# A change to a kernel

A Trainium2 kernel in raw Bass. Each change is traced through the code before it is run; then its result is given, and at the end why.

## The inputs

From the reference program:

~~~python
D_MODEL = 1024
BATCH = 1
SEQ = 256
DEPTH = 1
HEAD_DIM = 64
N_HEADS_NA = 8
N_HEADS_DIL = 8
D_NA = N_HEADS_NA * HEAD_DIM
D_DIL = N_HEADS_DIL * HEAD_DIM
D_MIX = D_NA + D_DIL
GRID_W = 64
NA_ROWS_MAX = 8
NA_COLS = 16
DIL_CONFIGS = ((128, 1), (512, 4), (2048, 16))
Q_BLOCK = 128
PEER_HEADS = 8
PEER_NKEYS = 128
PEER_N = PEER_NKEYS * PEER_NKEYS
PEER_DKEY = 256
PEER_TOPK = 16
PEER_TOKEN_BLOCK = 128
EPS = 1e-6
DEPTH_2 = 2
D_MIX_2 = D_MODEL
GLA_HEADS = 4
GLA_DK = 64
GLA_DV = 128
GLA_WIDTH = GLA_HEADS * GLA_DV
GLA_KEY_WIDTH = GLA_HEADS * GLA_DK
GLA_GATE_RANK = 16
GLA_GATE_TEMP = 16.0
GLA_CHUNK = 64
MLA_HEADS = 4
MLA_NOPE = 128
MLA_ROPE = 64
MLA_QK = MLA_NOPE + MLA_ROPE
MLA_DV = 128
MLA_WIDTH = MLA_HEADS * MLA_DV
MLA_Q_RANK = 256
MLA_KV_RANK = 128
ROPE_THETA = 10000.0
IN_SPLITS = (GLA_KEY_WIDTH, GLA_KEY_WIDTH, GLA_WIDTH, GLA_GATE_RANK, GLA_WIDTH,
             MLA_Q_RANK, MLA_KV_RANK, MLA_ROPE, MLA_WIDTH)
D_IN = sum(IN_SPLITS)
def setup_inputs(seed=0):
    out = dict(first_inputs(seed))
    for name, value in second_inputs(seed + 1).items():
        if name != "x":
            out[name + "_2"] = value
    return out
def setup_inputs(seed=0):
    import zlib
    import numpy as np
    out = dict(_drawn_inputs(seed))
    spreads = {}
    factors = {'norm1_g': 2.939,
     'out_norm_na_g': 3.858,
     'out_norm_dil_g': 3.702,
     'b_gla_gate_2': 8.0,
     'gla_norm_g_2': 4.926,
     'mla_q_norm_g_2': 8.0,
     'mla_kv_norm_g_2': 8.0,
     'q_head_g_2': 8.0,
     'k_head_g_2': 8.0}
    for name, (base, spread) in spreads.items():
        noise = np.random.default_rng([zlib.crc32(name.encode()), seed]).standard_normal(out[name].shape)
        drawn = base * np.exp(spread * noise) if base else spread * noise
        out[name] = __import__('jax').numpy.asarray(drawn.astype(out[name].dtype))
    for name, factor in factors.items():
        out[name] = (out[name] * factor).astype(out[name].dtype)
    return out
~~~

## The kernel

This version passes the check below. Parts that the changes do not touch are left out, as marked.

~~~python
from contextlib import ExitStack
import numpy as np
import concourse.bass as bass
from concourse import mybir
ALU = mybir.AluOpType
ACT = mybir.ActivationFunctionType
F32 = mybir.dt.float32
BF16 = mybir.dt.bfloat16
U32 = mybir.dt.uint32
I32 = mybir.dt.int32
AX = mybir.AxisListType
P = 128
S = 256
NT = S // P
D = 1024
KD = D // P
# ... lines 17 to 26 left out
SLOTS = PH * TOPK
GROUP = 8
NG = NT * SLOTS // GROUP
DEEP = 8
# ... lines 31 to 74 left out
class Banks:
# ... lines 76 to 81 left out
    def plan(self, name, bank=None):
        if bank is None:
            bank, self.next = self.next, (self.next + 1) % self.width
        self.jobs[name] = (bank, self.uses[bank], self.base is not None)
# ... lines 86 to 133 left out
def router_schedule():
    return [("q0", 0, 0), ("q0", 0, 1), ("s0", 0), ("q0", 1, 0), ("q0", 1, 1), ("hT", 1), ("s0", 1), ("first", 1), ("pq", 1, 0), ("pq", 1, 1), ("sc", 0, 1), ("pq", 2, 0)]
def late_router():
    return [[("pq", 2, 1)], [("sc", 0, 2), ("sc", 1, 0), ("sc", 1, 1)], [("pq", 3, 0)], [("sc", 1, 2)],
            [("pq", 3, 1)], [("sc", 0, 3), ("sc", 1, 3)]]
def mla_schedule():
    return [("ms", 0), ("ms", 1), ("cT2", 0), ("mPT", 0), ("ms", 2), ("ms", 3), ("first half", 0, 0), ("mPT", 1), ("mPV", 0),
            ("first half", 1, 0), ("mPT", 2), ("mPV", 1), ("mPT", 3), ("mPV", 2), ("mPV", 3)]
def plan_banks():
# ... lines 143 to 149 left out
    for job in front_schedule():
# ... lines 151 to 172 left out
        elif kind in ("ada", "PT"):
            b.plan(job)
    for job in y_schedule():
# ... lines 176 to 185 left out
    for job in router_schedule():
# ... lines 187 to 195 left out
        for job in jobs:
# ... lines 197 to 231 left out
    for at, job in enumerate([("qnT", 0), ("knT", 0), ("qnT", 1), ("knT", 1), ("qrT",), ("krT",)]):
        b.plan(job, at)
    b.plan(("mg", 1), 0)
    for kind, *rest in mla_schedule():
# ... lines 236 to 242 left out
        elif kind == "first half":
# ... lines 244 to 253 left out
class Chain:
    def __init__(self, eng, sem):
        self.eng, self.sem, self.n, self.turn = eng, sem, 0, None
# ... lines 257 to 259 left out
    def wait(self):
        self.eng.wait_ge(self.sem, self.n if self.turn is None else self.turn * self.per + self.n)
# ... lines 262 to 269 left out
def program(nc, x, c, ada_w, ada_b, norm1_g, w_in, na_rpb, out_norm_na_g, out_norm_dil_g, w_out, norm2_g,
            peer_wq, peer_subkeys, peer_u, peer_v, final_g, positions_2, norm_g_2, w_in_2, w_gla_gate_up_2,
# ... lines 272 to 274 left out
    with ctx:
        def sb(name, shape, dt=F32):
            return ctx.enter_context(nc.sbuf_tensor(name, shape, dt))
        def sem(name):
            return ctx.enter_context(nc.semaphore(name))
        banks = plan_banks()
        psum = ctx.enter_context(nc.psum_tensor("bank", [P, 8, 512], F32))
        bank = [psum[:, i, :] for i in range(8)]
        wring = sb("wring", [P, 4, 4096])
        xrow = sb("xrow", [P, NT, D])
        hrow = sb("hrow", [P, NT, D])
        hT = sb("hT", [P, KD, S])
        modb = sb("modb", [P, 6, D])
        gains = sb("gains", [P, 3, D])
        R = sb("R", [P, 16384])
        vec_rows = sb("vec_rows", [24, P])
        vec = sb("vec", [P, 24])
        gain1 = sb("gain1", [P, KD])
        shift1 = sb("shift1", [P, KD])
        early = sb("early", [P, D])
        last_row = sb("last_row", [P, D])
        pT = sb("pT", [P, 2, 512])
        const = sb("const", [P, NCONST - NT * S])
        na_window = early[:, 0:512].rearrange("p (t s) -> p t s", t=NT)
        skrow = early[:, 512:768].rearrange("p (s d) -> p s d", s=2)
        skT = early[:, 768:1024].rearrange("p (s d) -> p s d", s=2)
        ids = sb("ids", [P, NT * SLOTS], U32)
        gates = sb("gates", [P, NT * SLOTS])
        rope = sb("rope", [P, NT, 2, ROPE // 2])
        small = sb("small", [P, 256])
        def region(at, *shape, dt=F32):
            n = int(np.prod(shape))
            v = R[:, at:at + n] if dt == F32 else R[:, at:at + n].bitcast(dt)
            names = "abcd"[:len(shape)]
            return v if len(shape) == 1 else v.rearrange(
                f"p ({' '.join(names)}) -> p {' '.join(names)}", **dict(zip(names[1:], shape[1:])))
        kept = ["ident", "segment", "same_chunk", "causal", "inv_freq", "iota"]
        at_const, where = 0, {}
        for name in kept:
            a, b = CONST[name]
            where[name] = const[:, at_const:at_const + b - a]
            at_const += b - a
        ident, segment, causal, inv_freq, iota = (where[n] for n in ("ident", "segment", "causal", "inv_freq", "iota"))
        same_chunk = where["same_chunk"].bitcast(U32)
        first_sums = region(0, 4, 2, 512)
        ada_sum = [modb[:, 0, 0:512], modb[:, 0, 512:1024], modb[:, 1, 512:1024]]
        junk1 = modb[:, 1, 0:512].bitcast(BF16)
        bias = region(0, NH, NT, S)
        qkT = region(8192, 16, S)
        vrow = region(12288, NT, D)
        na_raw = [hrow[:, :, :].rearrange("p a b -> p (a b)").rearrange("p (h s) -> p h s", h=8), region(14336, 8, S)]
        Tm = region(14336, 2, NT, S)
        Em = region(15360, 2, NT, S)
        junk = R[:, 15872:16384].bitcast(BF16)
        pqT = region(0, 16, S)
        scores = region(4096, PIECES, 4, NKEY)
        one_piece = region(8192, 4, NKEY)
        cand = region(8704, 2, TOPK * TOPK)
        hit = region(9216, 4, TOPK, TOPK)
        top_v = region(10240, 2, 2, TOPK)
        top_i = region(10304, 2, 2, TOPK, dt=U32)
        best_v = region(10368, 2, TOPK)
        best_j = region(10400, 2, TOPK, dt=U32)
        best_ab = region(10432, 2, 2, TOPK, dt=U32)
        picked = region(10496, 2, 2, TOPK)
        shifted = region(10560, 2, TOPK)
        third_queries = region(10592, KD, 512)
        ytmp = region(14688, 512)
        urow = wring[:, 0:2, :].rearrange("p a (b d) -> p (a b) d", d=D)
        vgat = wring[:, 2:4, :].rearrange("p a (b d) -> p (a b) d", d=D)
        third_rows = region(10592, 4, D)
        fourth_row = hT[:, :, :].rearrange("p a b -> p (a b)").rearrange("p (r d) -> p r d", d=D)
        second_u = [third_rows[:, s, :] for s in range(4)] + [modb[:, s, :] for s in range(4)]
        second_v = [region(0, 4, D)[:, s, :] for s in range(4)] + [fourth_row[:, s, :] for s in range(2)] + [early[:, :], last_row[:, :]]
        def second(n, b):
# ... lines 350 to 366 stand in the diff
        ones = gates[:, 0:P]
        M = modb[:, :, :].rearrange("p a b -> p (a b)")
        def mod_region(at, *shape):
            n = int(np.prod(shape))
            names = "abcd"[:len(shape)]
            return M[:, at:at + n].rearrange(
                f"p ({' '.join(names)}) -> p {' '.join(names)}", **dict(zip(names[1:], shape[1:])))
        gqT = mod_region(0, 2, S)
        gkT = mod_region(512, 2, S)
        log_a = mod_region(1024, 2, S)
        gtmp = mod_region(1536, 2, S)
        bcum = mod_region(2048, 2, S)
        eb = mod_region(2560, 2, S)
        ki = mod_region(3072, 2, S)
        ke = mod_region(3584, 2, S)
        aT = mod_region(4096, NT, GH, P)
        keR = mod_region(5120, NT, 2, P)
        up = pT[:, :, 384:512]
        lrT = mod_region(5632, 256)
        lr_row = small[:, 160:192].rearrange("p (t r) -> p t r", t=NT)
        gv = region(0, NT, 512)
        state = region(1024, 3, 2, GDV)
        crow = region(1792, NT, CW)
        cqT = region(2688, 3, S)
        qrow = region(3456, NT, MH, QK)
        kvrow = region(4992, NT, MH, NOPE + MDV)
        qrr = region(7040, NT, MH, ROPE)
        krr = region(7552, NT, MH, ROPE)
        qnT = region(8064, MH, S)
        knT = region(9088, MH, S)
        qrT = region(10112, 2, S)
        krT = region(10624, 2, S)
        mT = region(11136, 2, 384)
        mE = region(11904, 2, 384)
        mPT = pT[:, :, 0:384]
        silu_g = region(12672, NT, 512)
        silu_m = region(13696, NT, 512)
        wide = region(14720, 768)
        kpe = region(15488, NT, ROPE)
        kpr = region(15616, NT, ROPE)
        gains2 = gains[:, 1:3, :].rearrange("p a b -> p (a b)")
        g_in, g_gla, g_q, g_kv = gains2[:, 0:1024], gains2[:, 1024:1152], gains2[:, 1152:1408], gains2[:, 1408:1536]
        g_qh, g_kh = gains2[:, 1536:1728], gains2[:, 1728:1920]
        def col(a, n=1):
            return small[:, a:a + n]
        cT, csil = col(0, 8), col(8, 8)
        ss, rstd = col(16, 16), col(32, 16)
        accmin = col(48, 4)
        rsum = small[:, 56:88].rearrange("p (t h) -> p t h", t=NT)
        rinv = small[:, 88:104].rearrange("p (t h) -> p t h", t=NT)
        bgate = col(104, 2)
        posf = col(106, 2)
        posi = small[:, 108:110].bitcast(I32)
        a8 = small[:, 112:128].rearrange("p (b s) -> p b s", b=2)
        g8 = small[:, 128:144].rearrange("p (b s) -> p b s", b=2)
        w8 = small[:, 144:160].rearrange("p (b s) -> p b s", b=2)
        decay = small[:, 192:200].rearrange("p (a c) -> p a c", a=2)
        ssh, rstdh = col(200, 24), col(224, 24)
        eps = col(248)
        minus_half = col(249)
        gsum = small[:, 208:224]
        ssg = col(240, 8)
        w_landed = [sem(f"w_landed{i}") for i in range(4)]
        bank_full = [sem(f"bank_full{i}") for i in range(8)]
        bank_free = [sem(f"bank_free{i}") for i in range(8)]
        x_landed, c_landed, const_landed, gains_landed = sem("x_landed"), sem("c_landed"), sem("const_landed"), sem("gains_landed")
        ident_landed, vec_landed = sem("ident_landed"), sem("vec_landed")
        first_half_landed = [sem(f"first_half_landed{i}") for i in range(4)]
        hT_modulated = sem("hT_modulated")
        squares_ready = sem("squares_ready")
        inv_rms_ready = sem("inv_rms_ready")
        heads_ready = sem("heads_ready")
        adab_landed, rpb_landed, dil_landed, sk_landed = sem("adab_landed"), sem("rpb_landed"), sem("dil_landed"), sem("sk_landed")
        fing_landed, gains2_landed = sem("fing_landed"), sem("gains2_landed")
        act_step, dve_step, pool_step = sem("act_step"), sem("dve_step"), sem("pool_step")
        consts_set = sem("consts_set")
        zeros_set = sem("zeros_set")
        silu_ready = sem("silu_ready")
        ada_summed = sem("ada_summed")
        half_summed = sem("half_summed")
        ang_ready = sem("ang_ready")
        rope_ready = sem("rope_ready")
        rstd_ready = sem("rstd_ready")
        rows_ready = sem("rows_ready")
        masked_ready = sem("masked_ready")
        exp_ready = sem("exp_ready")
        pv_done = sem("pv_done")
        x_ready = sem("x_ready")
        softmax_shift = sem("softmax_shift")
        gate_exp = sem("gate_exp")
        ids_ready = sem("ids_ready")
        first_head_ready = sem("first_head_ready")
        tables_landed = sem("tables_landed")
# ... lines 460 to 465 stand in the diff
        diag_ready = sem("diag_ready")
        v_free = sem("v_free")
        exp_gate = sem("exp_gate")
        dve_to_act = sem("dve_to_act")
        dve_to_pe = sem("dve_to_pe")
        m_masked, m_exp, m_pv = sem("m_masked"), sem("m_exp"), sem("m_pv")
        gains2_used = sem("gains2_used")
        linear_out_ready = sem("linear_out_ready")
        waits_passed = sem("waits_passed")
        last_half_left = sem("last_half_left")
        out_done = sem("out_done")
        def claim(pe, job, l=None):
            b, n = banks.before(job, l)
            if l is not None or n > 0:
                pe.wait_ge(bank_free[b], n)
            return bank[b]
        def full(ins, job):
            ins.then_inc(bank_full[banks.jobs[job][0]], 1)
        def await_full(eng, job, l=None):
            b, n = banks.before(job, l)
            eng.wait_ge(bank_full[b], n + 1)
            return bank[b]
        def free(ins, job):
            ins.then_inc(bank_free[banks.jobs[job][0]], 1)
        def drained(eng, job, l=None):
            b, n = banks.before(job, l)
            eng.wait_ge(bank_free[b], n + 1)
        def wait_alone(eng):
            eng.sem_inc(waits_passed, 1)
        def quad(ap):
            return ap.rearrange("p (a b) -> p a b", a=4)
        def chunk_dram(w, l, a, b):
            return w[l, :, a:b].rearrange("(k p) n -> p k n", p=P)
        W1 = []
        for place, job in ([(i, ("ada", i)) for i in range(4)]
                           + [(0, ("qk", 0, 1)), (1, ("qk", 1, 1)), (2, ("ada", 4)), (3, ("v", 2, 1)), (0, ("qk", 3, 1)),
                              (1, ("ada", 5)), (2, ("ada", 6)), (3, ("qk", 4, 1)), (0, ("ada", 7)), (1, ("v", 5, 1)),
                              (2, ("ada", 8)), (3, ("ada", 9)), (0, ("y", 0, 1)), (1, ("y", 1, 1)), (2, ("ada", 10)),
                              (3, ("ada", 11)), (2, ("first", 1)), (3, ("pq", 1, 1))]):
            w = {"ada": ada_w, "qk": w_in, "v": w_in, "y": w_out, "first": peer_wq, "pq": peer_wq}[job[0]]
            chunk = {"ada": lambda: ADA[job[1]], "first": lambda: 0}.get(job[0], lambda: job[1])()
            W1.append((w, 512 * chunk, job, place))
        W1_PLACE = {job: place for _, _, job, place in W1}
        W1_TURN = {job: sum(e[3] == place for e in W1[:n]) + 1 for n, (_, _, job, place) in enumerate(W1)}
        W1_USES = [sum(e[3] == place for e in W1) for place in range(4)]
        CPL = 8
        def slot512(n):
            return wring[:, n, :].rearrange("p (k m) -> p k m", k=KD)
        def weights1(pe, job):
            pe.wait_ge(w_landed[W1_PLACE[job]], 16 * W1_TURN[job])
            return slot512(W1_PLACE[job])
        DMAS2 = [1, 2, 1, 2, 1, 1, 1, 1]
        def landed2(eng, n, l):
            s = n % 4
            per = 16 * (DMAS2[s] + DMAS2[s + 4])
            here = 16 * sum(DMAS2[j] for j in range(s, n + 1, 4))
            eng.wait_ge(w_landed[s], l * per + 16 * W1_USES[s] + here)
            return wring[:, s, :]
        LAST2 = [("gqk", 1), ("c", 1), ("gv", 1), ("ukv", 1, 1), ("gg", 1), ("mg", 1), ("y2", 0, 1), ("y2", 1, 1)]
        block = ctx.enter_context(nc.Block())
        @block.sync
        def _(sp):
            occupant = {}
            for n, (w, a, job, place) in enumerate(W1):
                if place in occupant:
                    before = occupant[place]
                    if before[0] == "ada":
                        sp.wait_ge(ada_summed, before[1] + 1)
                    else:
# ... lines 535 to 541 left out
                if job == ("first", 1):
# ... lines 543 to 557 left out
                    sp.dma_start(d[:, :, LR:LR + CW], chunk_dram(w_in_2, l, O_C, O_C + CW)).then_inc(s, 16)
                else:
                    w, a = {0: (w_in_2, 0), 2: (w_in_2, O_V), 4: (w_in_2, O_GG), 5: (w_in_2, O_MG),
                            6: (w_out_2, 0), 7: (w_out_2, 512)}[n]
                    sp.dma_start(dst.rearrange("p (k m) -> p k m", k=KD), chunk_dram(w, l, a, a + 512)).then_inc(s, 16)
            sp.wait_ge(u_free, NG * GROUP)
            sp.wait_ge(v_free, NG * GROUP - 6)
            for n in range(4):
                if n == 2:
                    await_full(sp, ("peer", NT - 1, 1))
                layer_chunk(n, 0)
            with sp.Fori(0, LAYERS - 1) as l:
                for n in range(4, CPL):
                    await_full(sp, LAST2[n - 4], l)
                    layer_chunk(n, l)
                for n in range(4):
                    await_full(sp, LAST2[n + 4], l)
                    layer_chunk(n, l + 1)
            for n in range(4, CPL):
                await_full(sp, LAST2[n - 4], LAYERS - 1)
                layer_chunk(n, LAYERS - 1)
            sp.wait_ge(x_ready, NT * (3 + LAYERS) - 1)
            sp.dma_start(out[0, 0:P, :], xrow[:, 0, :]).then_inc(out_done, 16)
            sp.wait_ge(last_half_left, 1)
            sp.dma_start(out[0, P:S, 0:512], xrow[:, 1, 0:512]).then_inc(out_done, 16)
            sp.wait_ge(x_ready, NT * (3 + LAYERS))
            sp.dma_start(out[0, P:S, 512:1024], xrow[:, 1, 512:1024]).then_inc(out_done, 16)
            sp.wait_ge(out_done, 48)
        @block.gpsimd
        def _(pool):
            chain = Chain(pool, pool_step)
            chain.step(pool.memset(minus_half, -0.5))
            chain.link(pool.memset(modb[:, 2:6, :].rearrange("p a b -> p (a b)"), 0.0))
            pool.dma_start(modb[0:1, 2:6, :].rearrange("p a b -> p (a b)"), ada_b[:, 2 * D:6 * D]).then_inc(adab_landed, 16)
            pool.wait_ge(ang_ready, 1)
            pool.wait_ge(rstd_ready, 1)
            for t in range(NT):
                for g in range(2):
                    drained(pool, ("xT", t, g))
            for r in range(ROWS):
                pb, qt = 64 * (1 - r % 2), r // 2
                for kr in range(ROWS):
                    src = bass.AP(na_rpb.tensor, (kr - r + 7) * RPB_C - 48, [[1, 64], [RPB_R * RPB_C, 8], [1, 64]])
                    pool.dma_start(na_raw[qt][pb:pb + 64, :, kr * GRID_W:(kr + 1) * GRID_W], src).then_inc(rpb_landed, 16)
            await_full(pool, ("v", 2, 0))
            pool.dma_start(bias[:, 8:16, :, :].rearrange("p h t s -> p (h t s)"), dil_bias_const).then_inc(dil_landed, 16)
            await_full(pool, ("PT", 0))
            pool.dma_start(gains[:, 0, :], final_g.partition_broadcast(P)).then_inc(fing_landed, 16)
            pool.dma_start(gains[:, 2, 0:512], out_norm_na_g[0].partition_broadcast(P)).then_inc(gains_landed, 16)
            pool.dma_start(gains[:, 2, 512:1024], out_norm_dil_g[0].partition_broadcast(P)).then_inc(gains_landed, 16)
            pool.dma_start(gains[:, 1, :], norm2_g[0].partition_broadcast(P)).then_inc(gains_landed, 16)
            pool.dma_start(skrow[:, :, :], peer_subkeys[0].rearrange("s n d -> n s d")).then_inc(sk_landed, 16)
            def load_gains(l):
                at = 0
                for g, n in ((norm_g_2, 1024), (gla_norm_g_2, 128), (mla_q_norm_g_2, 256), (mla_kv_norm_g_2, 128),
                             (q_head_g_2, QK), (k_head_g_2, QK)):
                    pool.dma_start(gains2[:, at:at + n], g[l].partition_broadcast(P)).then_inc(gains2_landed, 16)
                    at += n
                pool.dma_start(bgate, b_gla_gate_2[l].rearrange("(a p) -> p a", p=P), allow_slow_non_contiguous=True).then_inc(gains2_landed, 16)
                pool.dma_start(up[0:LR, :, :], w_gla_gate_up_2[l].rearrange("k (a m) -> k a m", a=2)).then_inc(gains2_landed, 16)
            def gather(dst, table, index, landed):
                wait_alone(pool)
                pool.indirect_dma_start(dst, None, table, bass.IndirectOffsetOnAxis(index, 0)).then_inc(landed, 16)
            def u_rows(n, s, first=False):
                if n == DEEP:
                    if s == 0:
                        await_full(pool, ("sc", 1, 3))
                elif not first:
                    pool.wait_ge(u_free, (n - (1 if n < DEEP else 2)) * GROUP + s + 1)
# ... lines 627 to 638 stand in the diff
                    if ahead == 1:
                        pool.wait_ge(first_head_ready, 2)
                    if ahead == 2:
                        pool.wait_ge(ids_ready, 1)
                    if ahead < NG and ahead % GPP == 0:
                        pool.wait_ge(ids_ready, ahead // GPP + 1)
                    for s in range(GROUP):
                        if ahead < NG:
                            u_rows(ahead, s)
                        v_rows(n, s)
            def inverse_rms(n, *norms):
                pool.wait_ge(squares_ready, n)
                wait_alone(pool)
                for sums, _, dim in norms:
                    chain.step(pool.tensor_scalar(sums, sums, 1.0 / dim, EPS, ALU.mult, ALU.add))
                chain.wait()
                wait_alone(pool)
                for sums, dst, _ in norms:
                    chain.step(pool.tensor_tensor(dst, sums, minus_half.to_broadcast([P, sums.shape[-1]]), ALU.pow))
                chain.wait()
                pool.sem_inc(inv_rms_ready, 1)
            for g in range(2):
                inverse_rms(g + 1, (ss[:, 2 * g:2 * g + 2], rstd[:, 2 * g:2 * g + 2], 512))
            for t in range(NT):
                inverse_rms(3 + t, (ss[:, t:t + 1], rstd[:, t:t + 1], D))
            pool.wait_ge(rows_ready, 4 * NT)
            load_gains(0)
            pool.wait_ge(first_head_ready, 1)
            for s in range(GROUP):
                if s % (GROUP // 2) == 0:
                    await_full(pool, ("y", s // (GROUP // 2), 1))
                u_rows(0, s, first=True)
            for k in range(PIECES):
                piece(k)
            inverse_rms(5, (ss[:, 1:2], rstd[:, 1:2], D))
            def layer(l, last=False):
                inverse_rms(l * 5 + 6, (ss[:, 5:6], rstd[:, 5:6], D))
                inverse_rms(l * 5 + 7, (ss[:, 6:8], rstd[:, 6:8], QR), (ss[:, 8:10], rstd[:, 8:10], KVR))
                inverse_rms(l * 5 + 8, (ssh[:, 0:16], rstdh[:, 0:16], QK))
                inverse_rms(l * 5 + 9, (ssg, ssg, GDV))
                if not last:
                    pool.wait_ge(gains2_used, l + 1)
                    load_gains(l + 1)
                    inverse_rms(l * 5 + 10, (ss[:, 4:5], rstd[:, 4:5], D))
            for l in range(LAYERS):
                layer(l, l == LAYERS - 1)
        @block.scalar
        def _(act):
            chain = Chain(act, act_step)
            act.dma_start(cT, c[0].rearrange("(k p) -> p k", p=P), allow_slow_non_contiguous=True).then_inc(c_landed, 16)
            a, b = CONST["ident"]
            act.dma_start(ident, shape_const[:, a:b]).then_inc(ident_landed, 16)
            act.dma_start(xrow[:, :, :], x[0].rearrange("(t p) d -> p t d", p=P)).then_inc(x_landed, 16)
            act.dma_start(vec_rows[0:16, :], ada_b[0, 0:2 * D].rearrange("(k p) -> k p", p=P)).then_inc(vec_landed, 16)
            act.dma_start(vec_rows[16:24, :], norm1_g[0].rearrange("(k p) -> k p", p=P)).then_inc(vec_landed, 16)
            def squares(srcs, cols, junk=junk1):
                for src, i in zip(srcs, cols):
                    w = int(np.prod(src.shape[1:]))
                    chain.link(act.activation(junk[:, 0:w], src, ACT.Square, accum_out=ss[:, i:i + 1]))
                act.sem_inc(squares_ready, 1)
            def rms(srcs, dim, cols, junk=junk1):
                for src, i in zip(srcs, cols):
                    w = int(np.prod(src.shape[1:]))
                    chain.link(act.activation(junk[:, 0:w], src, ACT.Square, accum_out=ss[:, i:i + 1]))
                a, b = cols[0], cols[-1] + 1
                chain.link(act.activation(ss[:, a:b], ss[:, a:b], ACT.Ln, scale=1.0 / dim, bias=eps))
                act.activation(rstd[:, a:b], ss[:, a:b], ACT.Exp, scale=-0.5).then_inc(rstd_ready, 1)
            act.wait_ge(c_landed, 16)
            act.activation(csil, cT, ACT.Silu).then_inc(silu_ready, 1)
# ... lines 708 to 712 left out
            rms([xrow[:, t, :] for t in range(NT)], D, [0, 1], junk)
# ... lines 714 to 768 left out
                    evac_v(h, job[2])
                elif kind == "ada":
                    ada_out(h)
                elif kind == "S":
                    act.wait_ge(masked_ready, h + 1)
                    if h >= 2:
                        await_full(act, ("PT", h - 2))
                    for qt in range(NT):
                        i = 2 * (h % 2) + qt
                        act.activation(Em[:, h % 2, qt, :], Tm[:, h % 2, qt, :], ACT.Exp, scale=-1.0,
                                       bias=accmin[:, i:i + 1], accum_out=rsum[:, qt, h:h + 1]).then_inc(exp_ready, 1)
                elif kind == "norm":
                    norm_heads(0)
                elif kind == "oT":
                    evac_oT(0)
            norm_heads(1)
            ada_out(10)
            evac_oT(1)
            def rows_to_psum(t):
                act.wait_ge(rows_ready, 3 * NT + t + 1)
                for half in range(2):
                    pb = claim(act, ("h", t, half))
                    full(act.activation(pb[:, :], hrow[:, t, half * 512:(half + 1) * 512], ACT.Copy), ("h", t, half))
            for t in range(NT):
                act.wait_ge(x_ready, t + 1)
                squares([xrow[:, t, :]], [t])
                if t == 0:
                    ada_out(11)
                    evac_T("hT", None, [0])
            def exponentials_of_gates(k):
                act.wait_ge(softmax_shift, k + 1)
                wait_alone(act)
                act.activation(shifted, shifted, ACT.Exp).then_inc(gate_exp, 1)
            def gelu(n, b):
                act.wait_ge(u_free, (n + 1) * GROUP)
                act.activation(g8[:, b, :], a8[:, b, :], ACT.Gelu).then_inc(gelu_ready, 1)
            def diagonals(n, b, first=False):
                act.wait_ge(weights_ready, n + 1)
                for s in range(GROUP):
                    if not first:
                        act.wait_ge(v_free, (n - 2) * GROUP + s + 1)
                    act.activation(diag[b][:, s, :], ident, ACT.Copy, scale=w8[:, b, s:s + 1]).then_inc(diag_ready, 1)
            def evac_scores(job):
                _, t, g = job
                pb = await_full(act, job)
                free(act.activation(scores[:, 4 * t + g, :, :].rearrange("p a b -> p (a b)"), pb[:, :], ACT.Copy), job)
            def evac_queries(job):
                pb = await_full(act, job)
                if job[0] == "first":
                    t = job[1]
                    free(act.activation(pqT[:, 0:4, t * P:(t + 1) * P], quad(pb[:, :]), ACT.Copy), job)
                else:
                    i = 4 * job[1] + 2 * job[2]
                    free(act.activation(pqT[:, i:i + 2, :].rearrange("p a b -> p (a b)"), pb[:, :], ACT.Copy), job)
            def evac_router(job):
                if job[0] == "sc":
                    evac_scores(job)
                else:
                    evac_queries(job)
            for job in router_schedule():
                if job[0] == "hT":
                    evac_T("hT", None, [1])
                elif job[0] == "q0":
                    if job[2] == 1:
                        h = job[1]
                        pb = await_full(act, ("q0", h))
                        free(act.activation(pqT[:, 2 * h:2 * h + 2, 0:P], pb[:, 0:2 * P].rearrange("p (a b) -> p a b", a=2),
                                            ACT.Copy), ("q0", h))
                elif job[0] == "s0":
                    h = job[1]
# ... lines 839 to 854 stand in the diff
                        gelu(k * GPP + b, b % 2)
                        diagonals(k * GPP + b, b % 2, first and b < 2)
                    if early is not None and 0 < GPP * early + b <= len(late_router()):
                        for job in late_router()[GPP * early + b - 1]:
                            evac_router(job)
                    if finish and b == 1:
                        norm_after(0)
                    if finish and b == 2:
                        act.wait_ge(x_ready, NT + 2)
                        rms([xrow[:, 0, :]], D, [4], spent_row(0))
                    if b == (1 if first else 0) and not last:
                        exponentials_of_gates(k + 1)
            def spent_row(t):
                return hrow[:, t, 0:512].bitcast(BF16)
            def norm_after(t):
                act.wait_ge(x_ready, NT + 2 * t + 1)
                if t == 0:
                    rms([xrow[:, t, :]], D, [t], spent_row(t))
                else:
                    squares([xrow[:, t, :]], [t], spent_row(t))
            piece(0, first=True, early=0)
            piece(1, early=1)
            rows_to_psum(1)
            with act.Fori(2, PIECES // NT) as k:
                piece(k)
            piece(PIECES // NT, finish=True)
            with act.Fori(PIECES // NT + 1, PIECES - 1) as k:
                piece(k)
            piece(PIECES - 1, last=True)
            evac_T("zT", 0, [0])
            norm_after(1)
            def layer(l, last=False):
                act.wait_ge(x_ready, l * NT + NT * 3)
                squares([xrow[:, 1, :]], [5], junk)
                evac_T("zT", l, [1])
                for t in range(NT):
                    pb = await_full(act, ("c", t), l)
                    chain.link(act.activation(junk[:, 0:QR], pb[:, LR:LR + QR], ACT.Square, accum_out=ss[:, 6 + t:7 + t]))
                    chain.link(act.activation(junk[:, 0:KVR], pb[:, LR + QR:LR + QR + KVR], ACT.Square, accum_out=ss[:, 8 + t:9 + t]))
                    act.activation(lr_row[:, t, :], pb[:, 0:LR], ACT.Copy)
                    free(act.activation(crow[:, t, :], pb[:, LR:LR + CW], ACT.Copy), ("c", t))
                    if t == 0:
                        for j in range(2):
                            pb = await_full(act, ("gqk", j), l)
                            dst = (gqT, gkT)[j]
                            free(act.activation(dst.rearrange("p a b -> p (a b)"), pb[:, :], ACT.Copy,
                                                scale=GDK ** -0.5 if j == 0 else 1.0), ("gqk", j))
                chain.wait()
                act.sem_inc(squares_ready, 1)
                for t in range(NT):
                    pb = await_full(act, ("cT", t), l)
                    act.activation(lrT[0:LR, t * P:(t + 1) * P], pb[0:LR, 384:512], ACT.Copy)
                    free(act.activation(cqT[:, :, t * P:(t + 1) * P], pb[:, 0:384].rearrange("p (a b) -> p a b", a=3), ACT.Copy),
                         ("cT", t))
                def values(t):
                    pb = await_full(act, ("gv", t), l)
                    free(act.activation(gv[:, t, :], pb[:, :], ACT.Copy), ("gv", t))
                values(0)
                act.wait_ge(gains2_landed, l * 128 + 128)
                pb = await_full(act, ("gl",), l)
                for a in range(2):
                    chain.step(act.activation(gtmp[:, a, :], pb[:, a * S:(a + 1) * S], ACT.Abs, bias=bgate[:, a:a + 1]))
                chain.wait()
                gt = gtmp.rearrange("p a b -> p (a b)")
                chain.link(act.activation(gt, gt, ACT.Exp, scale=-1.0))
                act.activation(gt, gt, ACT.Ln, bias=1.0).then_inc(exp_gate, 1)
                def decays():
                    act.wait_ge(dve_to_act, l * 2 + 1)
                    act.activation(eb.rearrange("p a b -> p (a b)"), bcum.rearrange("p a b -> p (a b)"), ACT.Exp,
                                   scale=1.0 / GATE_TEMP).then_inc(exp_gate, 1)
# ... lines 925 to 1001 left out
        def _(pe):
# ... lines 1003 to 1010 left out
            def tile_products(kind, jobs, w, t, l=None, first=0):
                for g in range(2):
                    drained(pe, (kind, t, g), l)
                for j, job in enumerate(jobs, first):
# ... lines 1015 to 1165 left out
            def head_queries(h, i):
                w = weights1(pe, ("first", 1))
# ... lines 1168 to 1183 left out
            def first_queries(t):
                w = weights1(pe, ("first", 1))
                for g in range(2):
                    drained(pe, ("hT", t, g))
                pb = claim(pe, ("first", t))
# ... lines 1189 to 1192 left out
                full(last, ("first", t))
            def queries(job):
                _, ch, j = job
                if ch == 1:
                    w = weights1(pe, ("pq", 1, 1))
# ... lines 1198 to 1201 left out
            def score_keys(job):
                _, t, g = job
                drained(pe, ("skT",))
                if g == 0:
                    drained(pe, ("first", t))
                else:
                    drained(pe, ("pq", g, 0))
                    drained(pe, ("pq", g, 1))
# ... lines 1210 to 1215 left out
            def router_step(job):
                if job[0] == "sc":
# ... lines 1218 to 1221 left out
            for job in router_schedule():
# ... lines 1223 to 1226 left out
                elif job[0] == "first":
# ... lines 1228 to 1232 left out
            def peer_group(n, b, t, pair=None, closing=False):
                pb = [bank[banks.jobs[("peer", t, half)][0]] for half in range(2)]
                for s in range(GROUP):
                    rows_landed(pe, v_landed, n, b, s, pair)
                    pe.wait_ge(diag_ready, n * GROUP + s + 1)
                    for half in range(2):
                        last = pe.matmul(pb[half][:, :], diag[b][:, s, :], v_place(n, b, s)[:, half * 512:(half + 1) * 512],
                                         start=False, stop=closing and s == GROUP - 1, skip_group_check=True)
                        if closing and s == GROUP - 1:
                            full(last, ("peer", t, half))
                    if not (closing and s == GROUP - 1):
                        last.then_inc(v_free, 1)
            pe.wait_ge(ids_ready, 1)
            for t in range(NT):
# ... lines 1247 to 1252 left out
                if t == 0:
# ... lines 1254 to 1257 left out
                    for n in range(len(late_router()), DEEP):
                        peer_group(n, n % 2, t)
                with pe.Fori(max(t * NG // 4, DEEP // 2), (t + 1) * NG // 4 - t) as m:
# ... lines 1261 to 1270 left out
            def layer(l, final):
# ... lines 1272 to 1395 left out
                for kind, *rest in mla_schedule():
# ... lines 1397 to 1401 left out
                    elif kind == "first half":
# ... lines 1403 to 1456 left out
        def _(dve):
# ... lines 1458 to 1610 left out
            def add_gated(job, gate, ch, t, ready=None):
# ... lines 1612 to 1616 left out
                if ready is None:
# ... lines 1618 to 1636 left out
            def steps_done():
                chain.wait()
                if chain.turn is not None:
# ... lines 1640 to 1642 left out
            def choose(k, part, h0=0, h1=2, j0=0, j1=TOPK):
# ... lines 1644 to 1691 left out
                elif part == 16:
                    chain.step(dve.scalar_tensor_tensor(ids[:, here].rearrange("p (h k) -> p h k", h=nh), picked[:, h0:h1, 0, j0:j1],
# ... lines 1694 to 1706 left out
            for part in range(12, 17):
                choose(0, part, 0, 1, 0, GROUP)
            for part in range(9, 12):
                choose(0, part, 0, 1)
            for part in range(12, 17):
                choose(0, part, 0, 1, GROUP, TOPK)
# ... lines 1713 to 1724 left out
            def product(n, b, s, t, pair):
                rows_landed(dve, u_landed, n, b, s, pair)
# ... lines 1727 to 1729 left out
            def weights(n, b):
                dve.wait_ge(gelu_ready, n + 1)
                dve.tensor_tensor(w8[:, b, :], g8[:, b, :], gates[:, bass.ds(n * GROUP, GROUP)], ALU.mult).then_inc(weights_ready, 1)
            dve.wait_ge(rows_ready, 4 * NT)
            def second_head(s):
# ... lines 1735 to 1738 left out
                if s == GROUP - 1:
# ... lines 1740 to 1742 left out
            def piece(k, t, next_piece, first=False, finish=None, awaited=()):
                for b in range(GPP):
                    n = k * GPP + b
                    for s in range(GROUP):
                        product(n, b % 2, s, t, k * (GPP // 2) + b // 2)
                        if first and b == 0:
                            second_head(s)
                        if s == (0 if first and b == 1 else 1) and not (first and b == 0):
                            weights(n - 1, (b + 1) % 2)
                        if next_piece:
                            i = b * GROUP + s - (GROUP if first else 0)
                            if first and i == 0:
                                drained(dve, ("sc", 0, 1))
                            if 0 <= i < 16:
                                choose(k + 1, i)
                            if i == (15 if first else 16):
# ... lines 1759 to 1761 left out
                        if finish is not None and s in (5, 7):
# ... lines 1763 to 1780 left out
            def layer_norm(l, t, rms_count, x_count):
                dve.wait_ge(gains2_landed, l * 128 + 128)
                if rms_count is None:
# ... lines 1784 to 1791 left out
            piece(0, 0, True, first=True, awaited=[("sc", 0, 2)])
            piece(1, 0, True, awaited=[("sc", 0, 3)] + [("sc", 1, g) for g in range(4)])
# ... lines 1794 to 1985 left out
_INS = ["x", "c", "ada_w", "ada_b", "norm1_g", "w_in", "na_rpb", "out_norm_na_g", "out_norm_dil_g", "w_out", "norm2_g",
        "peer_wq", "peer_subkeys", "peer_u", "peer_v", "final_g", "positions_2", "norm_g_2", "w_in_2",
        "w_gla_gate_up_2", "b_gla_gate_2", "gla_norm_g_2", "mla_q_norm_g_2", "w_uq_2", "mla_kv_norm_g_2", "w_ukv_2",
        "q_head_g_2", "k_head_g_2", "w_out_2"]
def kernel(**inputs):
# ... lines 1991 to 2001 left out
    args.append(nc.dram_tensor("out_0", (1, S, D), F32, kind="ExternalOutput").ap())
# ... lines 2003 to 2005 left out
~~~

## The check

Each version is built for the chip and then run in the instruction-level simulator with its race detector on. The run must end, and the outputs must be finite and agree with the reference within bounds. A version can fail by a data race, a semaphore race, a deadlock, NaN or inf, wrong values, a read of memory that it has not written, or a refusal by the build. The simulator fills memory that was never written with NaN and refuses most reads of bytes that still belong to an earlier tile.

## Change 1, to the kernel above

~~~diff
--- before.py
+++ after.py
@@ -350,17 +350,23 @@
             return b % 2 == 0 and (not isinstance(n, int) or n >= DEEP)
         def u_place(n, b, s):
             return second_u[s] if second(n, b) else urow[:, s, :]
+        first_v = [region(5120, 3, D)[:, s, :] for s in range(3)] + [last_row[:, :]]
         def v_place(n, b, s):
+            if isinstance(n, int) and n == 0 and s >= GROUP // 2:
+                return first_v[s - GROUP // 2]
             return second_v[s] if second(n, b) else vgat[:, s, :]
         def rows_landed(eng, sems, n, b, s, pair=None):
             if pair is None:
                 pair = n // 2
+            apart = sems is v_landed and s >= GROUP // 2
             if second(n, b):
                 eng.wait_ge(sems[GROUP + s], pair * 16 - 16 * (DEEP // 2 - 1))
+            elif apart and isinstance(n, int) and n == 0:
+                eng.wait_ge(first_v_landed[s - GROUP // 2], 16)
             elif isinstance(n, int) and n < DEEP:
-                eng.wait_ge(sems[s], 16 * (n + 1))
+                eng.wait_ge(sems[s], 16 * (n + 1 - apart))
             else:
-                eng.wait_ge(sems[s], pair * 16 + 16 * (DEEP // 2 + 1))
+                eng.wait_ge(sems[s], pair * 16 + 16 * (DEEP // 2 + 1 - apart))
         diag = [modb[:, 4, :].rearrange("p (s m) -> p s m", m=P), region(15200, GROUP, P)]
         fourth_queries = modb[:, 0:4, :].rearrange("p a b -> p (a b)").rearrange("p (k m) -> p k m", k=KD)
         zeros = pT[:, 0, 0:P]
@@ -460,6 +466,7 @@
         queries_landed = {2: sem("third_queries_landed"), 3: sem("fourth_queries_landed")}
         u_landed = [sem(f"u_landed{i}") for i in range(2 * GROUP)]
         v_landed = [sem(f"v_landed{i}") for i in range(2 * GROUP)]
+        first_v_landed = [sem(f"first_v_landed{i}") for i in range(GROUP // 2)]
         u_free = sem("u_free")
         gelu_ready = sem("gelu_ready")
         weights_ready = sem("weights_ready")
@@ -627,12 +634,15 @@
                 i = n * GROUP + s
                 gather(u_place(n, n, s), peer_u[0], ids[:, i:i + 1], u_landed[s + GROUP * second(n, n)])
             def v_rows(n, s):
-                if 0 < n < DEEP or n > DEEP:
+                if n == 1 and s >= GROUP // 2:
+                    await_full(pool, ("pq", 1, 1))
+                elif 0 < n < DEEP or n > DEEP:
                     pool.wait_ge(v_free, (n - (1 if n < DEEP else 2)) * GROUP + s + 1)
-                elif n == 0 and s % (GROUP // 2) == 0:
-                    await_full(pool, ("first", 1) if s == 0 else ("pq", 1, 1))
+                elif n == 0 and s == 0:
+                    await_full(pool, ("first", 1))
                 i = n * GROUP + s
-                gather(v_place(n, n, s), peer_v[0], ids[:, i:i + 1], v_landed[s + GROUP * second(n, n)])
+                gather(v_place(n, n, s), peer_v[0], ids[:, i:i + 1],
+                       first_v_landed[s - GROUP // 2] if n == 0 and s >= GROUP // 2 else v_landed[s + GROUP * second(n, n)])
             def piece(k):
                 for n in range(k * GPP, (k + 1) * GPP):
                     ahead = n + 1
@@ -839,16 +849,16 @@
                     pb = await_full(act, ("s0", h))
                     free(act.activation(scores[:, 0, 2 * h:2 * h + 2, :].rearrange("p a b -> p (a b)"), pb[:, 0:2 * P], ACT.Copy),
                          ("s0", h))
-                elif job == ("pq", 2, 0):
-                    gelu(0, 0)
-                    diagonals(0, 0, first=True)
-                    evac_router(job)
                 else:
                     evac_router(job)
                 if job == ("s0", 1):
                     rows_to_psum(0)
                 elif job == ("pq", 1, 0):
                     exponentials_of_gates(0)
+                elif job == ("pq", 1, 1):
+                    gelu(0, 0)
+                elif job == ("sc", 0, 1):
+                    diagonals(0, 0, first=True)
             def piece(k, first=False, last=False, finish=False, early=None):
                 for b in range(GPP):
                     if not (first and b == 0):
~~~

### Trace

1. The diff, in order.
 - `first_v`: three 1024-word rows over `region(5120, 3, D)`, plus `last_row`. `v_place` sends group 0, s = 4..7, there.
 - `rows_landed`: `apart` (v side, s >= 4). Group 0 waits on `first_v_landed`; later counts on `v_landed[4..7]` drop by 16.
 - Four new semaphores `first_v_landed`.
 - `v_rows`: group 1, s >= 4 waits for `("pq", 1, 1)` instead of `v_free`. Group 0 waits only for `("first", 1)` at s = 0. The landing semaphore is switched.
 - ACT: `gelu(0, 0)` moves to after the evacuation of `("pq", 1, 1)`; `diagonals(0, 0, first=True)` to after that of `("sc", 0, 1)`.

2. What do the new rows overlap in R? They cover words 5120..8191. `scores = region(4096, PIECES, 4, NKEY)` is indexed `4 * t + g`, t in 0..1, g in 0..3, so PIECES is 8 with 512 words each: 4096..8191. `first_v[0]` covers pieces 2 and 3, `first_v[1]` 4 and 5, `first_v[2]` 6 and 7. Pieces 0 and 1 (4096..5119), which the router writes early through `s0` and `("sc", 0, 1)`, are disjoint. `pqT` ends at 4096 and `one_piece` starts at 8192. Bounds are exact.

3. Can ACT write a score piece while PE still reads group 0 from it? NG = 32 and PIECES = 8 give GPP = 4. In `piece(0, first=True, early=0)`, b = 1 takes `late_router()[0]`, which is `("pq", 2, 1)`, written to pqT. At b = 2 it takes `("sc", 0, 2), ("sc", 1, 0), ("sc", 1, 1)`: pieces 2, 4, 5. Before that, at b = 2, comes `diagonals(..., first and b < 2)` with first False, so `act.wait_ge(v_free, (n - 2) * GROUP + s + 1)` runs to (2-2)*8+8 = 8. PE raises `v_free` once per slot on the last matmul of the slot, and the Trainium skill's TensorE page states that matmuls start and complete in program order. Thus 8 means all group-0 slots are read. Pieces 6, 3 and 7 come at later steps. This closes the write-after-read, and the gather's own writes too: PE waits for 16 on each `first_v_landed` before those matmuls.

4. Can the gather overwrite something older at 5120..8191? `bias = region(0, NH, NT, S)` spans 0..8191 in the attention part. Pool waits on `rows_ready` 4*NT and `first_head_ready` before `u_rows(0, ...)`, and on `("first", 1)` before `v_rows(0, 0)`. `first_head_ready` belongs to the router, whose first scores already depend on the attention output having passed through y and norm. The bias readers themselves stand in left-out lines; no printed use of that range falls between attention and these gathers.

5. `last_row`: the only other printed name is `second_v[7]`, used from group 8. That gather has no direct `v_free` wait at n == DEEP. Pool has by then issued `v_rows(7, 7)`, which waited for `v_free` >= (7-1)*8+8 = 56, so group 0's eight reads are over. Closed.

6. Counts on `v_landed[s]`, s >= 4. Group 0 no longer increments it. Group 1 brings 16; the wait is 16*(1+1-1) = 16. Group 7: seven gathers, 112; the wait is 16*7 = 112. Group 8 is `second`, on `sems[GROUP + s]`: 4*16 - 48 = 16, one gather. Group 9, pair 4: 64 + 16*(5-1) = 128, eight gathers (1..7 and 9). Group 31, pair 15: 240 + 64 = 304 = 19 gathers (7 plus twelve odd groups 9..31). For s < 4, group 9 still needs 144 = 9 gathers. For u, `sems is v_landed` is False, so nothing changes. In the loops n is not an int, so the last branch with the given pair is taken; it has the same shift.

7. Could two gathers in flight share one semaphore? Group 1 is now the first user of `v_landed[4..7]`. Group 2 waits `v_free` >= 8+s+1, after PE consumed group 1 in that slot. Group 9 waits (9-2)*8+s+1, after group 7. The `first_v_landed` semaphores have one use each.

8. Group 1, s >= 4 has no `v_free` wait. Its destination is `vgat[:, 4..7]`, which lies in `wring[:, 3, :]`. Group 0 never touches it now. The previous tenant is the W1 chunk at place 3, `("pq", 1, 1)`; `await_full` of that job means PE finished reading it. Rows s < 4 are in wring slot 2, whose last tenant is `("first", 1)`; they keep both guards. The ids of group 1 are covered by `first_head_ready` >= 2 at `ahead == 1`, before `v_rows(0, ...)`.

9. Does the earlier `gelu(0, 0)` close a cycle? It waits `u_free` >= 8. Those come from DVE `product(0, ...)`, which needs the u rows of group 0; Pool gathers them after `first_head_ready` and the y banks, independent of `("sc", 0, 1)`. In DVE `piece`, `drained(dve, ("sc", 0, 1))` occurs at i = 0, that is b = 1, s = 0, after group 0's eight products and after `weights(0, 0)`. `second_head` runs among the products; its body is partly left out, but it works on piece 0, whose `s0` evacuations precede on ACT, and `exponentials_of_gates(0)` keeps its place before gelu.

10. Does PE stall in a loop? `score_keys(("sc", 0, 1))` needs `("pq", 1, 0)` and `("pq", 1, 1)` drained; both are evacuated before gelu. ACT then evacuates `("sc", 0, 1)`, and only then waits in `diagonals` for `weights_ready` >= 1. DVE issues `weights(0)` before its wait for that score, needing only `gelu_ready` 1. No cycle.

11. Pool: v rows of group 0 now go ahead without `("pq", 1, 1)`, and `u_rows(1, s)` waits `u_free` s+1, satisfied by products. `v_rows(1, 0)` waits `v_free` >= 1; PE needs rows of group 0 and `diag_ready`. Progress holds. gelu's and the diagonals' data waits travel with them.

12. Semaphores: the printed list is near 115, and four more stay below the 256 on the core, of which some are reserved. No SBUF is added.

13. No fault found. The riskiest access is ACT writing score pieces 2, 4 and 5 over rows that PE reads for group 0; `act.wait_ge(v_free, (n - 2) * GROUP + s + 1)` at n = 2 closes it. A left-out user of `last_row` or of R near 5120 remains the residual doubt. The forecast is a pass.

Verdict before the run: it passes the check (chance of passing: 84 in 100).

### Result

The version passed the check.

## Why change 1 passed

A near version failed with a semaphore race:

~~~text
SemaphoreRace: Pool (I-387) increments semaphore 183:v_landed4 from 16 to 32 and is not ordered after PE (I-4922)'s wait for it >= 16, which can be met by Pool (I-309) (incremented it to 16) and also by this update: on hardware the wait may pass after either.
~~~

From that version to this one:

~~~diff
--- before.py
+++ after.py
@@ -359,10 +359,13 @@
             if pair is None:
                 pair = n // 2
+            apart = sems is v_landed and s >= GROUP // 2
             if second(n, b):
                 eng.wait_ge(sems[GROUP + s], pair * 16 - 16 * (DEEP // 2 - 1))
+            elif apart and isinstance(n, int) and n == 0:
+                eng.wait_ge(first_v_landed[s - GROUP // 2], 16)
             elif isinstance(n, int) and n < DEEP:
-                eng.wait_ge(sems[s], 16 * (n + 1))
+                eng.wait_ge(sems[s], 16 * (n + 1 - apart))
             else:
-                eng.wait_ge(sems[s], pair * 16 + 16 * (DEEP // 2 + 1))
+                eng.wait_ge(sems[s], pair * 16 + 16 * (DEEP // 2 + 1 - apart))
         diag = [modb[:, 4, :].rearrange("p (s m) -> p s m", m=P), region(15200, GROUP, P)]
         fourth_queries = modb[:, 0:4, :].rearrange("p a b -> p (a b)").rearrange("p (k m) -> p k m", k=KD)
@@ -464,4 +467,5 @@
         u_landed = [sem(f"u_landed{i}") for i in range(2 * GROUP)]
         v_landed = [sem(f"v_landed{i}") for i in range(2 * GROUP)]
+        first_v_landed = [sem(f"first_v_landed{i}") for i in range(GROUP // 2)]
         u_free = sem("u_free")
         gelu_ready = sem("gelu_ready")
@@ -638,5 +642,6 @@
                     await_full(pool, ("first", 1))
                 i = n * GROUP + s
-                gather(v_place(n, n, s), peer_v[0], ids[:, i:i + 1], v_landed[s + GROUP * second(n, n)])
+                gather(v_place(n, n, s), peer_v[0], ids[:, i:i + 1],
+                       first_v_landed[s - GROUP // 2] if n == 0 and s >= GROUP // 2 else v_landed[s + GROUP * second(n, n)])
             def piece(k):
                 for n in range(k * GPP, (k + 1) * GPP):
~~~

The riskiest place is the group 1 gather into slots 4 to 7. It now waits only on `await_full(pool, ("pq", 1, 1))`, so it can be in flight with group 0's gather for the same `s`. Before the change, `pool.wait_ge(v_free, (n - (1 if n < DEEP else 2)) * GROUP + s + 1)` held group 1 until PE had consumed group 0's slot, so sharing `v_landed[s]` was ordered.

The near version drops that wait but keeps one semaphore. Its message says that PE's wait on `v_landed4` for 16 can be met by I-309, which raises it to 16, or by I-387, which raises it from 16 to 32. These are likely the gathers of groups 0 and 1 at s = 4.

The passing version sends group 0 to `first_v_landed[s - GROUP // 2]`, waits there for 16, and subtracts `apart` in the two later branches, which wait on `v_landed[s]`. Group 1 is then the first increment of `v_landed[4]`, and its wait is 16. Group 2 waits for `v_free` at 13, after PE has consumed group 1's slot 4.

The deciding rule is in the message, and the Trainium skill's DMA page agrees: two DMAs in flight on one semaphore can fill each other's count, so each in-flight slot that is waited for by itself needs its own. The near version on a chip: not run.

The trace in hindsight. The forecast was right. Step 7 decided it: it asks whether two gathers in flight share a semaphore, and finds group 1 to be the first user of `v_landed[4..7]` with group 2 held by `v_free`. Step 6 supplies the matching counts: 16, 112, 128 and 304. One sentence of step 6 is false: in the loops n is not an int, but `second(n, b)` is then true for even b, so those groups take the first branch on `sems[GROUP + s]` and only odd b reaches the last one. That branch's counts do not change, so the result of step 6 stands. Steps 3, 4 and 9 lean on left-out lines: `GPP`, other users of the region near 5120, and the body of `second_head`. The pass settles for the simulator the doubts about that region, `last_row` and the moved `gelu` and `diagonals`; it settles nothing about the chip.

To carry over. When a change gives two DMA gathers, each waited for by itself, separate destinations and drops the wait that kept them apart, check that their completions also have separate semaphores, or that the later increment is ordered after the earlier wait or after the increments that wait counted, and recount every later wait on the one that lost an increment.
